# A change to a kernel

A Trainium2 kernel in Tile. Each change is traced through the code before it is run; then its result is given, and at the end why.

## The inputs

From the reference program:

~~~python
D_MODEL = 1024
BATCH = 1
SEQ = 256
DEPTH = 2
HEAD_DIM = 64
A_HEADS = 6
B_HEADS = 5
C_HEADS = 5
MIX_WIDTH = (A_HEADS + B_HEADS + C_HEADS) * HEAD_DIM
DILATED_PATTERNS = ((128, 1), (512, 4), (2048, 16))
MLA_Q_RANK = 256
MLA_KV_RANK = 128
MLA_NOPE_DIM = 64
MLA_ROPE_DIM = 32
MLA_V_DIM = HEAD_DIM
IDX_HEADS = 8
IDX_DIM = 64
IDX_ROPE_DIM = 32
TOPK_MAX = 256
D_FF = 2816
MACARON_WEIGHT = 0.5
N_BUCKETS = 32
MAX_DISTANCE = 128
ROPE_THETA = 10000.0
QBLOCK = 128
RMS_EPS = 1e-6
N_MOD = 9
NEG_INF = -1e30
IN_SPLITS = (A_HEADS * HEAD_DIM, A_HEADS * HEAD_DIM, A_HEADS * HEAD_DIM,
             MLA_Q_RANK, MLA_KV_RANK, MLA_ROPE_DIM,
             C_HEADS * HEAD_DIM, C_HEADS * HEAD_DIM, C_HEADS * HEAD_DIM,
             IDX_HEADS * IDX_DIM, IDX_DIM, IDX_HEADS)
IN_WIDTH = sum(IN_SPLITS)
kernel_name = 'hybrid_dilated_mla_dsa_macaron_adaln'
~~~

The reference program's inputs, by name, type and shape:

~~~text
x: float32 [1, 256, 1024]
c: float32 [1, 1024]
positions: int32 [1, 256]
rel_bias: float32 [32, 11]
ada_w: float32 [2, 1024, 9216]
ada_b: float32 [2, 9216]
norm_ffn1: float32 [2, 1024]
ffn1_w_gu: float32 [2, 1024, 5632]
ffn1_w_down: float32 [2, 2816, 1024]
norm_mix: float32 [2, 1024]
w_in: float32 [2, 1024, 3112]
mla_q_norm: float32 [2, 256]
mla_w_uq: float32 [2, 256, 480]
mla_kv_norm: float32 [2, 128]
mla_w_ukv: float32 [2, 128, 640]
idx_k_norm: float32 [2, 64]
w_out: float32 [2, 1024, 1024]
norm_ffn2: float32 [2, 1024]
ffn2_w_gu: float32 [2, 1024, 5632]
ffn2_w_down: float32 [2, 2816, 1024]
final_norm: float32 [1024]
~~~

## The kernel

This version passes the check below. Parts that the changes do not touch are left out, as marked.

~~~python
from contextlib import ExitStack
import numpy as np
import concourse.bass as bass
import concourse.tile as tile
from concourse import mybir
from concourse._compat import with_exitstack
from concourse.masks import make_identity
F32 = mybir.dt.float32
F32R = mybir.dt.float32r
I32 = mybir.dt.int32
AF = mybir.ActivationFunctionType
ALU = mybir.AluOpType
PSUM = bass.MemoryType.PSUM
DRAM = bass.MemoryType.DRAM
P = 128
DEPTH = 2
D = 1024
KD = D // P
T = 256
NT = T // P
DFF = 2816
NB = DFF // 256
HD = 64
AH, BH, CH = 6, 5, 5
EPS = 1e-6
HP = 400
NEG = -1e30
TOPK = T // 4
IDXH = 8
QA, KA, VA, CQ, CKV, KR, QC, KC, VC, IQ, IK, IW = (
    0, 384, 768, 1152, 1408, 1536, 1568, 1888, 2208, 2528, 3040, 3104)
IN_W = 3112
G1W = 488
SH1, SC1, G1, SH2, SC2, G2, SH3, SC3, G3 = range(9)
MOD_COLS = (SH1, SC1, SH2, SC2, SH3, SC3)
NCOLS = 8 + DEPTH * 24 + DEPTH * len(MOD_COLS) * KD
ROPE_INV = [1.0, 0.5623413324356079, 0.3162277638912201, 0.17782793939113617,
# ... lines 38 to 40 left out
BUCKET_FIRST = [0, 1, 2, 3, 4, 5, 6, 7, 8, 9, 10, 11, 12, 13, 14, 15,
                16, 19, 21, 24, 27, 31, 35, 40, 46, 52, 59, 67, 77, 87, 99, 113]
def ada_unit(l, v, i):
    return ("kc", "ada_w", l, (2 * i, 2 * i + 2), [(v * D, D)])
def gu_unit(name, l, b, side):
    if b == 0:
        return ("kc", name, l, (4 * side, 4 * side + 4), [(0, 256), (DFF, 256)])
    return ("ck", name, l, (0, KD), [(side * DFF + b * 256, 256)])
def dn_unit(name, l, b):
    return ("kc", name, l, (2 * b, 2 * b + 2), [(0, D)])
def win_unit(l, kind, ks, segs):
    return (kind, "w_in", l, ks, segs)
def wo_unit(l, c0, c1):
    return ("rows", "w_out", l, (c0, c1), [(0, D)])
def up_unit(l, part):
    return ("up", part, l, None, None)
def unit_len(u):
    kind, name, l, ks, segs = u
    if kind == "up":
        return 2 * 480 if name == "uq" else 640
    if kind == "rows":
        return 2 * D
    return (ks[1] - ks[0]) * sum(n for _, n in segs)
def unit_data(u, inp):
# ... lines 65 to 67 left out
    if kind == "up":
        return inp["mla_w_ukv"][l].reshape(P, BH, 2, HD).transpose(0, 2, 1, 3).reshape(P, -1)
    w = inp[name][l]
    if kind == "rows":
# ... lines 72 to 78 left out
def g1_units(l):
    segs = [(CQ, 384), (IK, 64), (KR, 32), (IW, 8)]
    return [win_unit(l, "kc", (0, 4), segs), win_unit(l, "kc", (4, 8), segs)]
def g2_units(l):
    return [win_unit(l, "kc", (0, 4), [(IQ, 512)]), win_unit(l, "kc", (4, 8), [(IQ, 512)])]
def c_units(l):
    return [win_unit(l, "ck", (0, 8), [(QC, 256)]), win_unit(l, "ck", (0, 8), [(QC + 256, 256)]),
            win_unit(l, "ck", (0, 8), [(QC + 512, 256)]), win_unit(l, "kc", (0, 8), [(VC + 128, 192)])]
def a_units(l):
    return [win_unit(l, "ck", (0, 8), [(QA + P * j, P), (KA + P * j, P)]) for j in range(3)]
def av_units(l):
    return [win_unit(l, "kc", (0, 4), [(VA, 384)]), win_unit(l, "kc", (4, 8), [(VA, 384)])]
WO_ORDER = [(3, 4), (5, 6), (7, 0), (1, 2)]
class Stream:
    def __init__(self):
        self.units = []
    def add(self, u):
        self.units.append(u)
def spread(n, parts, i):
    return n * (i + 1) // parts - n * i // parts
@with_exitstack
def trunk(ctx, tc, stream, x, cols, rows, positions, rel_bias, ada_b, final_norm, onehot, addc, inv, out, order):
    nc = tc.nc
    V, S, G, PE, SY = nc.vector, nc.scalar, nc.gpsimd, nc.tensor, nc.sync
    cst = ctx.enter_context(tc.tile_pool(name="cst", bufs=1))
    wk = ctx.enter_context(tc.tile_pool(name="wk", bufs=2))
    ps = ctx.enter_context(tc.tile_pool(name="ps", bufs=4, space=PSUM))
    dr = ctx.enter_context(tc.tile_pool(name="dr", bufs=1, space=DRAM))
    off = [0]
    cnt = [0]
    def nm(s):
        cnt[0] += 1
        return f"{s}_{cnt[0]}"
    def load(u, tag="raw"):
        n = unit_len(u)
        if tag == "raw":
            t = wk.tile([P, 2048], F32, tag="raw", name=nm("raw"), bufs=3)
        else:
            t = x4(nm("up"))
        SY.dma_start(t[:, :n], stream[off[0]:off[0] + P * n].rearrange("(p n) -> p n", p=P))
        off[0] += P * n
        order.append(u)
        return t
    def x4(name, dt=F32):
        return wk.tile([P, D], dt, tag="x4", name=name, bufs=9)
    def split(src, big=False):
        n = src.shape[1]
        if big:
            hi, lo = x4(nm("xhi"), F32R), x4(nm("xlo"), F32R)
        else:
            hi = wk.tile([P, 1024], F32R, tag="hi", name=nm("hi"), bufs=6)
            lo = wk.tile([P, 1024], F32R, tag="lo", name=nm("lo"), bufs=6)
        S.copy(hi[:, :n], src)
        V.tensor_sub(lo[:, :n], src, hi[:, :n].bitcast(F32))
        return hi, lo
    def split_unit(t, n, big=False):
        h = n // 2
        return [split(t[:, 0:h], big), split(t[:, h:n], big)]
    def psB():
        return ps.tile([P, 512], F32, tag="B", name=nm("pb"))
    def psA():
        return ps.tile([P, 512], F32, tag="A", name=nm("pa"))
    def mm3(o, a, b, asl, bsl, first, last):
        ah, al = a
        bh, bl = b
        PE.matmul(o, ah[asl], bh[bsl], start=first, stop=False)
        PE.matmul(o, ah[asl], bl[bsl], start=False, stop=False)
        PE.matmul(o, al[asl], bh[bsl], start=False, stop=last)
    h = []
    for t in range(NT):
        ht = cst.tile([P, D], F32, name=f"h{t}")
        h.append(ht)
    colt = cst.tile([P, NCOLS], F32, name="colt")
    SY.dma_start(colt, cols)
    pos_i = cst.tile([P, NT], I32, name="pos_i")
    SY.dma_start(pos_i, positions)
    invt = cst.tile([P, 16], F32, name="invt")
    SY.dma_start(invt, bass.AP(tensor=inv.tensor, offset=inv.offset, ap=[[0, P], [1, 16]]))
    ident = cst.tile([P, P], F32, name="ident")
    make_identity(nc, ident)
    identr = cst.tile([P, P], F32R, name="identr")
    V.tensor_copy(identr, ident)
    ones_f = wk.tile([P, T], F32, tag="sil", name="ones_f")[:, 0:P]
    V.memset(ones_f, 1.0)
    ones_c = cst.tile([P, 1], F32, name="ones_c")
    V.memset(ones_c, 1.0)
    ones_r = cst.tile([P, P], F32R, name="ones_r")
    V.tensor_copy(ones_r, ones_f)
    mhalf = cst.tile([P, 4], F32, name="mhalf")
    V.memset(mhalf, -0.5)
    invn = cst.tile([P, 3], F32, name="invn")
    for i, w in enumerate((256, 128, 64)):
        V.memset(invn[:, i:i + 1], 1.0 / w)
    cond = cst.tile([P, KD], F32, name="cond")
    S.activation(cond, colt[:, 0:8], AF.Silu)
    def rsqrt(dst, src):
        G.tensor_tensor(dst, src, mhalf[:, :src.shape[1]], op=ALU.pow)
    cosf = cst.tile([P, NT, 32], F32, name="cosf")
    sinf = cst.tile([P, NT, 32], F32, name="sinf")
    def rope_tables():
        pos = cst.tile([P, NT], F32, name="pos")
        V.tensor_copy(pos, pos_i)
        a = cst.tile([P, NT, 16], F32, name="rt_a")
        k = cst.tile([P, NT, 16], F32, name="rt_k")
        kh = cst.tile([P, NT, 16], F32, name="rt_kh")
        kl = cst.tile([P, NT, 16], F32, name="rt_kl")
        for t in range(NT):
            V.tensor_scalar(a[:, t], invt, pos[:, t:t + 1], None, op0=ALU.mult)
        magic = 1.5 * 2.0 ** 23
        two_pi = 2.0 * np.pi
        def bits(v, n):
            e = np.floor(np.log2(abs(v)))
            q = 2.0 ** (e - n + 1)
            return float(np.round(v / q) * q)
# ... lines 193 to 196 left out
        V.tensor_scalar(k, k, magic, None, op0=ALU.add)
        V.tensor_scalar(k, k, -magic, None, op0=ALU.add)
        V.tensor_scalar(kh, k, 1.0 / 4096.0, None, op0=ALU.mult)
        V.tensor_scalar(kh, kh, magic, None, op0=ALU.add)
        V.tensor_scalar(kh, kh, -magic, None, op0=ALU.add)
        V.tensor_scalar(kh, kh, 4096.0, None, op0=ALU.mult)
# ... lines 203 to 208 left out
        V.tensor_tensor(kl, a, k, op=ALU.max)
# ... lines 210 to 214 left out
    nbias = AH + CH + 1
    biasm = cst.tile([P, nbias, T], F32, name="biasm")
    def bias_tables():
        rb = cst.tile([32, nbias], F32, name="rb")
        V.memset(rb, 0.0)
        G.dma_start(rb[:, 0:AH + CH], rel_bias)
        oh = wk.tile([P, D], F32, tag="tok", name="oh")
# ... lines 222 to 225 left out
        g = wk.tile([P, D], F32, tag="tok", name="gtab")
        G.dma_start(g[0:nbias, 512:1024], addc)
        V.tensor_add(g[0:nbias, 0:512], p[0:nbias, :], g[0:nbias, 512:1024])
        scr = dr.tile([nbias, 512], F32, name="scr")
        G.dma_start(scr, g[0:nbias, 0:512])
        flip = wk.tile([P, T], F32, tag="sil", name="flip")[:, 0:P]
        G.memset(flip, 0.0)
        G.affine_select(out=flip, in_=flip, compare_op=ALU.not_equal, fill=1.0, base=-(P - 1),
                        pattern=[[1, P]], channel_multiplier=1)
        src = scr[:, :]
        for q in range(nbias // 4):
            s = wk.tile([P, D], F32, tag="tok", name=nm("brev"))
# ... lines 238 to 243 left out
    class Ada:
        def __init__(self, l, v):
            self.l, self.v, self.i = l, v, 0
            self.acc = None
# ... lines 248 to 266 left out
        def finish(self):
            l, v, acc = self.l, self.v, self.acc
            if v in (G1, G2, G3):
                hi, lo = split(acc)
                g = wk.tile([P, D], F32, tag="gate", name=nm("gate"), bufs=1)
# ... lines 272 to 282 left out
            m = wk.tile([P, KD], F32, tag="modc", name=nm("modc"), bufs=8)
# ... lines 284 to 292 left out
    class Jobs:
        def __init__(self, jobs, parts):
            self.q = [Ada(*j) for j in jobs]
            self.n = 4 * len(jobs)
            self.parts, self.i = parts, 0
        def run(self):
            for _ in range(spread(self.n, self.parts, self.i)):
                self.q[0].step()
                if self.q[0].i == 4:
                    self.q.pop(0)
            self.i += 1
    def rstd_of(t, z):
        ss = wk.tile([P, 4], F32, tag="ss", name=nm("ss"), bufs=4)
        for j in range(2):
            js = slice(j * 512, (j + 1) * 512)
            S.activation(z[:, js], h[t][:, js], AF.Square, scale=1.0 / 32.0, accum_out=ss[:, j:j + 1])
        V.scalar_tensor_tensor(ss[:, 2:3], ss[:, 0:1], EPS, ss[:, 1:2], op0=ALU.add, op1=ALU.add)
        rsqrt(ss[:, 3:4], ss[:, 2:3])
        return ss[:, 3:4]
    def norm_a(t, bank=None):
        z = wk.tile([P, D], F32, tag="tok", name=nm("z"))
# ... lines 314 to 326 left out
    def norm_b(t, nT, z, pp, a, sh):
        for j in range(2):
            for c in range(4):
                k = 4 * j + c
                o = z[:, k * P:(k + 1) * P]
                if j == 0:
                    V.tensor_scalar(o, pp[j][:, c * P:(c + 1) * P], a[:, k:k + 1], sh[:, k:k + 1],
                                    op0=ALU.mult, op1=ALU.add)
                else:
                    S.activation(o, pp[j][:, c * P:(c + 1) * P], AF.Identity, bias=sh[:, k:k + 1], scale=a[:, k:k + 1])
            zz = z[:, j * 512:(j + 1) * 512].rearrange("p (c t) -> p c t", c=4)
            hs = nT[0][:, 4 * j:4 * j + 4, t * P:(t + 1) * P]
            S.copy(hs, zz)
            V.tensor_sub(nT[1][:, 4 * j:4 * j + 4, t * P:(t + 1) * P], zz, hs.bitcast(F32))
    def norm(l, vsc, vsh, early=None):
        nT = [wk.tile([P, KD, T], F32R, tag=f"nT{i}", name=nm("nT"), bufs=1) for i in range(2)]
        def one(t):
            with tc.high_priority(offset=HP):
                z, pp = norm_a(t) if early is None else early[t]
                norm_b(t, nT, z, pp, mods[l, vsc], mods[l, vsh])
        return nT, [lambda t=t: one(t) for t in range(NT)]
    def residual(t, j, acc, g):
        z = wk.tile([P, T * 2], F32, tag="rz", name=nm("rz"))
        js = slice(j * 512, (j + 1) * 512)
        with tc.high_priority(offset=HP):
            V.tensor_tensor(z, acc[t][j], g[:, js], op=ALU.mult)
            V.tensor_add(h[t][:, js], h[t][:, js], z)
    def rowacc(acc, t, js_, a, w, first, last):
        ts_ = slice(t * P, (t + 1) * P)
        for x, y in ((0, 0), (0, 1), (1, 0)):
            for j in js_:
                PE.matmul(acc[t][j], a[x][:, ts_], w[y][:, j * 512:(j + 1) * 512],
                          start=first and x + y == 0, stop=last and x == 1)
    def chunk_tile():
        return (wk.tile([P, T], F32R, tag="chh", name=nm("chh"), bufs=6),
                wk.tile([P, T], F32R, tag="chl", name=nm("chl"), bufs=6))
    def ffn(l, wgu, wdn, nT, norm_fns, jobs, gate_v, first=False):
        acc = [[None, None], [None, None]]
        skew = 2
        gu_units_, dn_units_, act = {}, {}, {}
        def get_gu(b):
            if b not in gu_units_:
                gg = split_unit(load(gu_unit(wgu, l, b, 0)), 2048)
                uu = split_unit(load(gu_unit(wgu, l, b, 1)), 2048)
                gu_units_[b] = (gg, uu)
            return gu_units_[b]
        def gu_mm(p, f):
            gg, uu = get_gu(f // 2)
            for w, o in ((gg[f % 2], 0), (uu[f % 2], 256)):
                for k in range(KD):
                    mm3(p[:, o:o + T], w, (nT[0][:, k], nT[1][:, k]), (slice(None), slice(k * P, (k + 1) * P)),
                        slice(None), k == 0, k == KD - 1)
        def gu_rows(t):
            p = psB()
            ws = [w for side in get_gu(0) for w in side]
            for k in range(KD):
                a = [n[:, k, t * P:(t + 1) * P] for n in nT]
                cs = slice((k % 2) * 512, (k % 2 + 1) * 512)
                mm3(p, a, ws[k // 2], slice(None), (slice(None), cs), k == 0, k == KD - 1)
            sil = wk.tile([P, T], F32, tag="sil", name=nm("sil"))
            S.activation(sil, p[:, 0:256], AF.Silu)
            pr = wk.tile([P, T], F32, tag="pr", name=nm("pr"))
            V.tensor_tensor(pr, sil, p[:, 256:512], op=ALU.mult)
            return pr
        def gu_act(p, f):
            sil = wk.tile([P, T], F32, tag="sil", name=nm("sil"))
            S.activation(sil, p[:, 0:256], AF.Silu)
            pr = wk.tile([P, T], F32, tag="pr", name=nm("pr"))
            V.tensor_tensor(pr, sil, p[:, 256:512], op=ALU.mult)
            ch = chunk_tile()
            S.copy(ch[0], pr)
            V.tensor_sub(ch[1], pr, ch[0].bitcast(F32))
            act[f] = ch
        def down(f, t, js_):
            rowacc(acc, t, js_, act[f], dn_units_[f // 2][f % 2], f == 0, f == 2 * NB - 1)
        for t in range(NT):
            norm_fns[t]()
        pr = [gu_rows(t) for t in range(NT)]
        for f in range(2):
            p = psB()
            for t in range(NT):
                PE.transpose(p[:, t * P:(t + 1) * P], pr[t][:, f * P:(f + 1) * P], ident)
            act[f] = chunk_tile()
            S.copy(act[f][0], p[:, 0:T])
            V.tensor_sub(act[f][1], p[:, 0:T], act[f][0].bitcast(F32))
        for b in range(NB):
            get_gu(b)
            for f in (2 * b, 2 * b + 1):
                if b:
                    p = psB()
                    gu_mm(p, f)
                    with tc.high_priority(offset=HP):
                        gu_act(p, f)
            dn_units_[b] = split_unit(load(dn_unit(wdn, l, b)), 2048, b >= NB - skew)
            jobs.run()
            if b == 6 and first:
                bias_tables()
                rope_tables()
            if b == 1:
                for t in range(NT):
                    for j in range(2):
                        acc[t][j] = psA()
            for bd in ([NB - skew - 1] if b == NB - 1 else [b - 1] if 1 <= b < NB - skew else []):
                for f in (2 * bd, 2 * bd + 1):
                    for t in range(NT):
                        down(f, t, range(2))
        for t in range(NT):
            for j in range(2):
                for f in range(2 * (NB - skew), 2 * NB):
                    down(f, t, [j])
                residual(t, j, acc, mods[l, gate_v])
    def rope_inplace(xv, t, g):
        ta = wk.tile([P, T], F32, tag="sil", name=nm("ta"))
        tb = wk.tile([P, T], F32, tag="pr", name=nm("tb"))
        t1 = ta[:, 0:32 * g].rearrange("p (g d) -> p g d", g=g)
        t2 = tb[:, 0:32 * g].rearrange("p (g d) -> p g d", g=g)
        V.tensor_tensor(t1, xv, cosf[:, t, None, :].to_broadcast([P, g, 32]), op=ALU.mult)
        V.tensor_tensor(t2[:, :, 0:16], xv[:, :, 16:32], sinf[:, t, None, 0:16].to_broadcast([P, g, 16]), op=ALU.mult)
        V.tensor_tensor(t2[:, :, 16:32], xv[:, :, 0:16], sinf[:, t, None, 16:32].to_broadcast([P, g, 16]), op=ALU.mult)
        V.tensor_add(xv, t1, t2)
    def mixer(l, nT, norm_fns, jobs):
        sl = slice(None)
        gains = wk.tile([P, 448], F32, tag="gains", name=nm("gains"), bufs=1)
        SY.dma_start(gains, bass.AP(tensor=rows.tensor, offset=rows.offset + l * 448, ap=[[0, P], [1, 448]]))
        def tok_proj(p, t, ws, w0, width):
            k = 0
            nk = sum(n for _, n in ws)
            for w, n in ws:
                for i in range(n):
                    a = (nT[0][:, k, t * P:(t + 1) * P], nT[1][:, k, t * P:(t + 1) * P])
                    wv = w0(i)
                    PE.matmul(p, a[0], w[0][:, wv], start=(k == 0), stop=False)
                    PE.matmul(p, a[0], w[1][:, wv], start=False, stop=False)
                    PE.matmul(p, a[1], w[0][:, wv], start=False, stop=(k == nk - 1))
                    k += 1
        def kc_split(units):
            ws = []
            for u in units:
                n = unit_len(u)
                nk = u[3][1] - u[3][0]
                for w in split_unit(load(u), n):
                    ws.append((w, nk // 2))
            return ws, n // nk
        def tok_full(t, units_ws, width):
            p = psA()
            tok_proj(p[:, 0:width], t, units_ws, lambda i: slice(i * width, (i + 1) * width), width)
            return p
        norm_fns[0]()
        w1, wd1 = kc_split(g1_units(l))
        kn, iw = [], []
        ikr, cqk = [], []
        norm_fns[1]()
        for t in range(NT):
            p = tok_full(t, w1, wd1)
            st = wk.tile([P, 12], F32, tag="st", name=nm("st"), bufs=2)
            cc = wk.tile([P, 488], F32, tag="cc", name=nm("cc"), bufs=2)
            for i, (a, b) in enumerate(((0, 256), (256, 384), (384, 448))):
                S.activation(cc[:, a:b], p[:, a:b], AF.Square, accum_out=st[:, i:i + 1])
            V.tensor_tensor(st[:, 3:6], st[:, 0:3], invn, op=ALU.mult)
            V.tensor_scalar(st[:, 6:9], st[:, 3:6], EPS, None, op0=ALU.add)
            rsqrt(st[:, 9:12], st[:, 6:9])
            for i, (a, b) in enumerate(((0, 256), (256, 384), (384, 448))):
                V.scalar_tensor_tensor(cc[:, a:b], p[:, a:b], st[:, 9 + i:10 + i], gains[:, a:b],
                                       op0=ALU.mult, op1=ALU.mult)
            S.copy(cc[:, 448:480], p[:, 448:480])
            S.activation(cc[:, 480:488], p[:, 480:488], AF.Copy, scale=float(IDXH ** -0.5 * HD ** -0.5))
            rope_inplace(bass.AP(tensor=cc.tensor, offset=cc[:, 384:385].offset, ap=[cc[:, 384:385].ap[0], [64, 2], [1, 32]]), t, 2)
            cqk.append(cc)
            rep = wk.tile([P, T], F32, tag="sil", name=nm("rep"))[:, 0:P].rearrange("p (a b) -> p a b", a=2)
            V.tensor_copy(rep, cc[:, None, 384:448].to_broadcast([P, 2, HD]))
            ikr.append(rep)
        w2, wd2 = kc_split(g2_units(l))
        tok = []
        for t in range(NT):
            tk = wk.tile([P, D], F32, tag="tok", name=nm("iqq"))
            p = tok_full(t, w2, wd2)
            S.copy(tk[:, 0:512], p)
            rope_inplace(tk[:, 0:512].rearrange("p (g d) -> p g d", g=8)[:, :, 0:32], t, 8)
            tok.append(tk)
        uq = load(up_unit(l, "uq"), "acc")
        ukv = load(up_unit(l, "ukv"), "acc")
        c4 = x4(nm("cT"))
        cT = c4[:, 0:768].rearrange("p (c t) -> p c t", c=3)
        ikT = c4[:, 768:1024]
        for t in range(NT):
            ts_ = slice(t * P, (t + 1) * P)
            p = psB()
            for i in range(3):
                PE.transpose(p[:, i * P:(i + 1) * P], cqk[t][:, i * P:(i + 1) * P], ident)
            PE.transpose(p[:, 384:512], ikr[t].rearrange("p a b -> p (a b)"), ident)
            S.copy(cT[:, :, ts_], p[:, 0:384].rearrange("p (c t) -> p c t", c=3))
            V.tensor_copy(ikT[:, ts_], p[:, 384:512])
        iqT = x4(nm("iqT")).rearrange("p (c t) -> p c t", c=4)
        for t in range(NT):
            p = psB()
            for i in range(4):
                PE.transpose(p[:, i * P:(i + 1) * P], tok[t][:, i * P:(i + 1) * P], ident)
            S.copy(iqT[:, :, t * P:(t + 1) * P], p.rearrange("p (c t) -> p c t", c=4))
        work = wk.tile([P, 384], F32, tag="work", name=nm("work"), bufs=1)
        msk = wk.tile([P, 384], F32R, tag="msk", name=nm("msk"), bufs=1)
        causal = biasm[:, nbias - 1, :]
        for hh in range(IDXH):
            hs = slice((hh % 2) * 64, (hh % 2) * 64 + 64)
            p = psB()
            PE.matmul(p[:, 0:128], iqT[hs, hh // 2, 0:128], ikT[hs, 0:128], start=True, stop=True)
            PE.matmul(p[:, 128:384], iqT[hs, hh // 2, 128:256], ikT[hs, 0:256], start=True, stop=True)
            rel = wk.tile([P, 384], F32, tag="neg", name=nm("rel"), bufs=2)
            S.activation(rel, p[:, 0:384], AF.Relu)
            for t, (a, b) in enumerate(((0, 128), (128, 384))):
                other = causal[:, 128:256] if t == 0 else causal
                V.scalar_tensor_tensor(work[:, a:b], rel[:, a:b], cqk[t][:, 480 + hh:481 + hh],
                                       other if hh == 0 else work[:, a:b], op0=ALU.mult, op1=ALU.add)
        m8 = wk.tile([P, 2, 8], F32, tag="m8", name=nm("m8"), bufs=1)
        for r in range(TOPK // 8):
            for t, (a, b) in enumerate(((0, 128), (128, 384))):
                V.max(m8[:, t], work[:, a:b])
                V.match_replace(work[:, a:b], m8[:, t], work[:, a:b], -3.4e38)
        V.tensor_scalar(msk, work, -3.2e38, -(2.0 ** 100), op0=ALU.is_gt, op1=ALU.mult)
        ktok, vB = [], x4(nm("vB"))[:, 0:768].rearrange("p (t c) -> p t c", t=NT)
        for t in range(NT):
            ts_ = slice(t * P, (t + 1) * P)
            p = psA()
            for i in range(2):
                PE.matmul(p[:, 0:480], cT[:, i, ts_], uq[:, i * 480:(i + 1) * 480], start=(i == 0), stop=(i == 1))
            S.activation(tok[t][:, 512:992], p[:, 0:480], AF.Copy, scale=float(96 ** -0.5))
            rope_inplace(tok[t][:, 512:992].rearrange("p (g d) -> p g d", g=BH)[:, :, 64:96], t, BH)
            kt = wk.tile([P, 480], F32, tag="ktok", name=nm("ktok"), bufs=2)
            ktv = kt.rearrange("p (g d) -> p g d", g=BH)
            p = psA()
            PE.matmul(p[:, 0:320], cT[:, 2, ts_], ukv[:, 0:320], start=True, stop=True)
            S.copy(ktv[:, :, 0:64], p[:, 0:320].rearrange("p (g d) -> p g d", g=BH))
            p = psA()
            PE.matmul(p[:, 0:320], cT[:, 2, ts_], ukv[:, 320:640], start=True, stop=True)
            S.copy(vB[:, t, 0:320], p[:, 0:320])
            V.tensor_copy(ktv[:, :, 64:96], cqk[t][:, None, 448:480].to_broadcast([P, BH, 32]))
            ktok.append(kt)
        def wchunk(p, w, c0):
            for k in range(KD):
                mm3(p[:, c0:c0 + 256], w, (nT[0][:, k], nT[1][:, k]), (sl, slice(k * P, (k + 1) * P)), sl,
                    k == 0, k == KD - 1)
        def qk_tiles():
            return [c for n in ("q", "k") for x in [x4(nm(n))] for c in (x[:, 0:256], x[:, 256:512], x[:, 512:768])]
        cu = c_units(l)
        cw = []
        for u in cu[:3]:
            cw += split_unit(load(u), 2048)
        qkC = qk_tiles()
        for i in range(5):
            p = psA()
            wchunk(p, cw[i], 0)
            if i < 2:
                S.activation(qkC[i], p[:, 0:256], AF.Copy, scale=0.125)
                continue
            for half in range(2):
                src = p[half * 64:half * 64 + 64, 0:256]
                s = 2 * i + half
                if s < CH:
                    S.activation(qkC[s // 2][(s % 2) * 64:(s % 2) * 64 + 64, :], src, AF.Copy, scale=0.125)
                else:
                    j = s - CH
                    V.tensor_copy(qkC[3 + j // 2][(j % 2) * 64:(j % 2) * 64 + 64, :], src)
        cv = [(w, 4) for w in split_unit(load(cu[3]), 8 * 192)]
        vC = x4(nm("vC"))[:, 0:768].rearrange("p (t c) -> p t c", t=NT)
        for t in range(NT):
            p = psA()
            tok_proj(p[:, 0:128], t, [(cw[5], 8)], lambda i: slice(i * 128, (i + 1) * 128), 128)
            tok_proj(p[:, 128:320], t, cv, lambda i: slice(i * 192, (i + 1) * 192), 192)
            S.copy(vC[:, t, 0:320], p[:, 0:320])
        otok = []
        def head(qT, kT, v, hv, bias, use_mask, hout):
            p = psB()
            PE.matmul(p[:, 0:128], qT[:, 0:128], kT[:, 0:128], start=True, stop=not use_mask)
            if use_mask:
                PE.matmul(p[:, 0:128], identr, msk[:, 0:128], start=False, stop=True)
            PE.matmul(p[:, 128:384], qT[:, 128:256], kT[:, 0:256], start=True, stop=not use_mask)
            if use_mask:
                PE.matmul(p[:, 128:384], identr, msk[:, 128:384], start=False, stop=True)
            neg = wk.tile([P, 384], F32, tag="neg", name=nm("neg"), bufs=2)
            sm = wk.tile([P, 6], F32, tag="sm", name=nm("sm"), bufs=4)
            for t, (a, b) in enumerate(((0, 128), (128, 384))):
                V.tensor_tensor_reduce(out=neg[:, a:b], in0=p[:, a:b], in1=bias[:, 128:256] if t == 0 else bias,
                                       op0=ALU.add, op1=ALU.min, scale=-1.0, scalar=3.0e38, accum_out=sm[:, t:t + 1])
            pe = wk.tile([P, 384], F32, tag="pe", name=nm("pe"), bufs=2)
            for t, (a, b) in enumerate(((0, 128), (128, 384))):
                S.activation(pe[:, a:b], neg[:, a:b], AF.Exp, bias=sm[:, t:t + 1], scale=-1.0,
                             accum_out=sm[:, 2 + t:3 + t])
            V.reciprocal(sm[:, 4:6], sm[:, 2:4])
            pt = psB()
            for i in range(3):
                PE.transpose(pt[:, i * P:(i + 1) * P], pe[:, i * P:(i + 1) * P], ident)
            pT = wk.tile([P, 384], F32, tag="pT", name=nm("pT"), bufs=2)
            if hout % 2:
                S.copy(pT, pt[:, 0:384])
            else:
                V.tensor_copy(pT, pt[:, 0:384])
            hv = slice(hv * HD, (hv + 1) * HD)
            PE.matmul(p[:, 384:448], pT[:, 0:128], v[:, 0, hv], start=True, stop=True)
            PE.matmul(p[:, 448:512], pT[:, 128:256], v[:, 0, hv], start=True, stop=False)
            PE.matmul(p[:, 448:512], pT[:, 256:384], v[:, 1, hv], start=False, stop=True)
            if not otok:
                for t in range(NT):
                    otok.append(wk.tile([P, D], F32, tag="tok", name=nm("otok")))
            for t in range(NT):
                V.tensor_scalar(otok[t][:, hout * HD:(hout + 1) * HD], p[:, 384 + t * HD:448 + t * HD],
                                sm[:, 4 + t:5 + t], None, op0=ALU.mult)
        qkB = []
        for hh in range(BH):
            p = psB()
            for t in range(NT):
                PE.transpose(p[0:96, t * P:(t + 1) * P], tok[t][:, 512 + hh * 96:512 + (hh + 1) * 96], ident)
                PE.transpose(p[0:96, 256 + t * P:256 + (t + 1) * P], ktok[t][:, hh * 96:(hh + 1) * 96], ident)
            qk = wk.tile([96, 512], F32, tag="qkB", name=nm("qkB"), bufs=3)
            S.copy(qk, p[0:96, :])
            qkB.append(qk)
        au = a_units(l)
        qkA = qk_tiles()
        def a_chunk(j):
            w = split_unit(load(au[j]), 2048)
            if j < 2:
                jobs.run()
            p = psA()
            wchunk(p, w[0], 0)
            wchunk(p, w[1], 256)
            S.activation(qkA[j], p[:, 0:256], AF.Copy, scale=0.125)
            V.tensor_copy(qkA[3 + j], p[:, 256:512])
        def headB(i):
            head(qkB[i][:, 0:256], qkB[i][:, 256:512], vB, i, causal, False, AH + i)
        def headC(i):
            hs = slice((i % 2) * 64, (i % 2) * 64 + 64)
            head(qkC[i // 2][hs, :], qkC[3 + i // 2][hs, :], vC, i, biasm[:, AH + i, :], True, AH + BH + i)
        def headA(i):
            hs = slice((i % 2) * 64, (i % 2) * 64 + 64)
            head(qkA[i // 2][hs, :], qkA[3 + i // 2][hs, :], vA, i, biasm[:, i, :], False, i)
        a_chunk(0)
        headB(0)
        headB(1)
        a_chunk(1)
        headB(2)
        headB(3)
        a_chunk(2)
        headB(4)
        headC(0)
        av, wda = kc_split(av_units(l))
        vA = x4(nm("vA"))[:, 0:768].rearrange("p (t c) -> p t c", t=NT)
        for t in range(NT):
            p = tok_full(t, av, wda)
            S.copy(vA[:, t, :], p[:, 0:384])
        for i in range(1, CH):
            headC(i)
        acc = [[psA() for _ in range(2)] for _ in range(NT)]
        seq = [c for pr in WO_ORDER for c in pr]
        oT, wo = {}, {}
        def prep(ci):
            c = seq[ci]
            if ci % 2 == 0:
                u = wo_unit(l, *WO_ORDER[ci // 2])
                wo[ci], wo[ci + 1] = split_unit(load(u), 2048, ci == 6)
            p = psB()
            for t in range(NT):
                PE.transpose(p[:, t * P:(t + 1) * P], otok[t][:, c * P:(c + 1) * P], ident)
            chn = chunk_tile()
            S.copy(chn[0], p[:, 0:256])
            V.tensor_sub(chn[1], p[:, 0:256], chn[0].bitcast(F32))
            oT[ci] = chn
        def wout(ci, t, js_):
            rowacc(acc, t, js_, oT[ci], wo[ci], ci == 0, ci == 7)
        for ci in range(5):
            headA(ci)
            prep(ci)
            for t in range(NT):
                wout(ci, t, range(2))
        headA(5)
        for ci in range(5, 8):
            prep(ci)
        for t in range(NT):
            for j in range(2):
                for ci in (5, 6, 7):
                    wout(ci, t, [j])
                residual(t, j, acc, mods[l, G2])
    start = Jobs([(0, SC1), (0, SH1)], 2)
    start.run()
    for t in range(NT):
        SY.dma_start(h[t], x[t * P:(t + 1) * P, :])
    early = [norm_a(t, psA) for t in range(NT)]
    start.run()
    plan = {(0, 1): [(0, G1), (0, SC2), (0, SH2), (0, SC3)], (0, 2): [(0, SH3), (0, G2)],
            (0, 3): [(0, G3), (1, SC1), (1, SH1), (1, SC2), (1, SH2)],
            (1, 1): [(1, G1), (1, SC3), (1, SH3)], (1, 2): [(1, G2)], (1, 3): [(1, G3)]}
    for l in range(DEPTH):
# ... lines 716 to 721 left out
        ffn(l, "ffn2_w_gu", "ffn2_w_down", nT, fns, Jobs(plan[l, 3], NB), G3)
    fn = x4("fn")
    SY.dma_start(fn, bass.AP(tensor=final_norm.tensor, offset=final_norm.offset, ap=[[0, P], [1, D]]))
    for t in range(NT):
        z = wk.tile([P, D], F32, tag="tok", name=nm("fz"))
        r = rstd_of(t, z)
        for j in range(2):
            js = slice(j * 512, (j + 1) * 512)
            V.scalar_tensor_tensor(z[:, js], h[t][:, js], r, fn[:, js], op0=ALU.mult, op1=ALU.mult)
            SY.dma_start(out[t * P:(t + 1) * P, js], z[:, js])
def shape_tables():
    i = np.arange(512)
    d = 255 - i
    bucket = np.searchsorted(np.asarray(BUCKET_FIRST), np.maximum(d, 0), side="right") - 1
    onehot = ((bucket[None, :] == np.arange(32)[:, None]) & (d >= 0)[None, :]).astype(np.float32)
    cnt = (d >= 0) * ((d <= 128).astype(int) + (d % 4 == 0) + (d % 16 == 0))
    la = np.where(cnt > 0, np.log(np.maximum(cnt, 1)), NEG).astype(np.float32)
    lc = np.where(d >= 0, 0.0, NEG).astype(np.float32)
    return onehot, np.stack([la] * AH + [lc] * (CH + 1))
def build(order, arrays, out_shape):
    import concourse.bacc as bacc
    nc = bacc.Bacc("TRN2", target_bir_lowering=False, num_devices=1)
    aps = {n: nc.dram_tensor(f"in_{n}_dram", s, mybir.dt.from_np(np.dtype(t)), kind="ExternalInput").ap()
           for n, (s, t) in arrays.items()}
    o = nc.dram_tensor("out_0_dram", out_shape, F32, kind="ExternalOutput").ap()
    with tile.TileContext(nc, schedule_with_timeline_sim=True) as tc:
        trunk(tc, aps["stream"], aps["x"], aps["cols"], aps["rows"], aps["positions"], aps["rel_bias"],
              aps["ada_b"], aps["final_norm"], aps["onehot"], aps["addc"], aps["inv"], o, order)
    return nc
_STREAM_LEN = DEPTH * (D * 9 * D + 2 * (D * 2 * DFF + DFF * D) + D * IN_W + D * D + 256 * 480 + 128 * 640)
# ... lines 752 to 782 left out
~~~

## The check

Each version is built for the chip and then run in the instruction-level simulator with its race detector on. The run must end, and the outputs must be finite and agree with the reference within bounds. A version can fail by a data race, a semaphore race, a deadlock, NaN or inf, wrong values, a read of memory that it has not written, or a refusal by the build. The simulator fills memory that was never written with NaN and refuses most reads of bytes that still belong to an earlier tile. Tile gives a tile its slot at its first write; tiles of one tag take their slots in the order in which the code first writes them, while other ready work may be reordered; a deadlock over slots is found when the kernel is built.

## Change 1, to the kernel above

~~~diff
--- before.py
+++ after.py
@@ -88,7 +88,7 @@
     return [win_unit(l, "ck", (0, 8), [(QA + P * j, P), (KA + P * j, P)]) for j in range(3)]
 def av_units(l):
     return [win_unit(l, "kc", (0, 4), [(VA, 384)]), win_unit(l, "kc", (4, 8), [(VA, 384)])]
-WO_ORDER = [(3, 4), (5, 6), (7, 0), (1, 2)]
+WO_ORDER = [(0, 1), (2, 3), (4, 5), (6, 7)]
 class Stream:
     def __init__(self):
         self.units = []
@@ -435,15 +435,16 @@
                 for f in range(2 * (NB - skew), 2 * NB):
                     down(f, t, [j])
                 residual(t, j, acc, mods[l, gate_v])
-    def rope_inplace(xv, t, g):
-        ta = wk.tile([P, T], F32, tag="sil", name=nm("ta"))
-        tb = wk.tile([P, T], F32, tag="pr", name=nm("tb"))
+    def rope_inplace(xv, t, g, eng=None, tags=("sil", "pr")):
+        E = eng or V
+        ta = wk.tile([P, T], F32, tag=tags[0], name=nm("ta"))
+        tb = wk.tile([P, T], F32, tag=tags[1], name=nm("tb"))
         t1 = ta[:, 0:32 * g].rearrange("p (g d) -> p g d", g=g)
         t2 = tb[:, 0:32 * g].rearrange("p (g d) -> p g d", g=g)
-        V.tensor_tensor(t1, xv, cosf[:, t, None, :].to_broadcast([P, g, 32]), op=ALU.mult)
-        V.tensor_tensor(t2[:, :, 0:16], xv[:, :, 16:32], sinf[:, t, None, 0:16].to_broadcast([P, g, 16]), op=ALU.mult)
-        V.tensor_tensor(t2[:, :, 16:32], xv[:, :, 0:16], sinf[:, t, None, 16:32].to_broadcast([P, g, 16]), op=ALU.mult)
-        V.tensor_add(xv, t1, t2)
+        E.tensor_tensor(t1, xv, cosf[:, t, None, :].to_broadcast([P, g, 32]), op=ALU.mult)
+        E.tensor_tensor(t2[:, :, 0:16], xv[:, :, 16:32], sinf[:, t, None, 0:16].to_broadcast([P, g, 16]), op=ALU.mult)
+        E.tensor_tensor(t2[:, :, 16:32], xv[:, :, 0:16], sinf[:, t, None, 16:32].to_broadcast([P, g, 16]), op=ALU.mult)
+        E.tensor_tensor(xv, t1, t2, op=ALU.add)
     def mixer(l, nT, norm_fns, jobs):
         sl = slice(None)
         gains = wk.tile([P, 448], F32, tag="gains", name=nm("gains"), bufs=1)
@@ -522,26 +523,27 @@
             for i in range(4):
                 PE.transpose(p[:, i * P:(i + 1) * P], tok[t][:, i * P:(i + 1) * P], ident)
             S.copy(iqT[:, :, t * P:(t + 1) * P], p.rearrange("p (c t) -> p c t", c=4))
+        causal = biasm[:, nbias - 1, :]
         work = wk.tile([P, 384], F32, tag="work", name=nm("work"), bufs=1)
         msk = wk.tile([P, 384], F32R, tag="msk", name=nm("msk"), bufs=1)
-        causal = biasm[:, nbias - 1, :]
-        for hh in range(IDXH):
-            hs = slice((hh % 2) * 64, (hh % 2) * 64 + 64)
-            p = psB()
-            PE.matmul(p[:, 0:128], iqT[hs, hh // 2, 0:128], ikT[hs, 0:128], start=True, stop=True)
-            PE.matmul(p[:, 128:384], iqT[hs, hh // 2, 128:256], ikT[hs, 0:256], start=True, stop=True)
-            rel = wk.tile([P, 384], F32, tag="neg", name=nm("rel"), bufs=2)
-            S.activation(rel, p[:, 0:384], AF.Relu)
-            for t, (a, b) in enumerate(((0, 128), (128, 384))):
-                other = causal[:, 128:256] if t == 0 else causal
-                V.scalar_tensor_tensor(work[:, a:b], rel[:, a:b], cqk[t][:, 480 + hh:481 + hh],
-                                       other if hh == 0 else work[:, a:b], op0=ALU.mult, op1=ALU.add)
-        m8 = wk.tile([P, 2, 8], F32, tag="m8", name=nm("m8"), bufs=1)
-        for r in range(TOPK // 8):
-            for t, (a, b) in enumerate(((0, 128), (128, 384))):
-                V.max(m8[:, t], work[:, a:b])
-                V.match_replace(work[:, a:b], m8[:, t], work[:, a:b], -3.4e38)
-        V.tensor_scalar(msk, work, -3.2e38, -(2.0 ** 100), op0=ALU.is_gt, op1=ALU.mult)
+        def index_scores():
+            for hh in range(IDXH):
+                hs = slice((hh % 2) * 64, (hh % 2) * 64 + 64)
+                p = psB()
+                PE.matmul(p[:, 0:128], iqT[hs, hh // 2, 0:128], ikT[hs, 0:128], start=True, stop=True)
+                PE.matmul(p[:, 128:384], iqT[hs, hh // 2, 128:256], ikT[hs, 0:256], start=True, stop=True)
+                rel = wk.tile([P, 384], F32, tag="neg", name=nm("rel"), bufs=2)
+                S.activation(rel, p[:, 0:384], AF.Relu)
+                for t, (a, b) in enumerate(((0, 128), (128, 384))):
+                    other = causal[:, 128:256] if t == 0 else causal
+                    V.scalar_tensor_tensor(work[:, a:b], rel[:, a:b], cqk[t][:, 480 + hh:481 + hh],
+                                           other if hh == 0 else work[:, a:b], op0=ALU.mult, op1=ALU.add)
+            m8 = wk.tile([P, 2, 8], F32, tag="m8", name=nm("m8"), bufs=1)
+            for r in range(TOPK // 8):
+                for t, (a, b) in enumerate(((0, 128), (128, 384))):
+                    V.max(m8[:, t], work[:, a:b])
+                    V.match_replace(work[:, a:b], m8[:, t], work[:, a:b], -3.4e38)
+            V.tensor_scalar(msk, work, -3.2e38, -(2.0 ** 100), op0=ALU.is_gt, op1=ALU.mult)
         ktok, vB = [], x4(nm("vB"))[:, 0:768].rearrange("p (t c) -> p t c", t=NT)
         for t in range(NT):
             ts_ = slice(t * P, (t + 1) * P)
@@ -549,7 +551,7 @@
             for i in range(2):
                 PE.matmul(p[:, 0:480], cT[:, i, ts_], uq[:, i * 480:(i + 1) * 480], start=(i == 0), stop=(i == 1))
             S.activation(tok[t][:, 512:992], p[:, 0:480], AF.Copy, scale=float(96 ** -0.5))
-            rope_inplace(tok[t][:, 512:992].rearrange("p (g d) -> p g d", g=BH)[:, :, 64:96], t, BH)
+            rope_inplace(tok[t][:, 512:992].rearrange("p (g d) -> p g d", g=BH)[:, :, 64:96], t, BH, G, ("pra", "prb"))
             kt = wk.tile([P, 480], F32, tag="ktok", name=nm("ktok"), bufs=2)
             ktv = kt.rearrange("p (g d) -> p g d", g=BH)
             p = psA()
@@ -558,7 +560,7 @@
             p = psA()
             PE.matmul(p[:, 0:320], cT[:, 2, ts_], ukv[:, 320:640], start=True, stop=True)
             S.copy(vB[:, t, 0:320], p[:, 0:320])
-            V.tensor_copy(ktv[:, :, 64:96], cqk[t][:, None, 448:480].to_broadcast([P, BH, 32]))
+            G.tensor_copy(ktv[:, :, 64:96], cqk[t][:, None, 448:480].to_broadcast([P, BH, 32]))
             ktok.append(kt)
         def wchunk(p, w, c0):
             for k in range(KD):
@@ -568,15 +570,15 @@
             return [c for n in ("q", "k") for x in [x4(nm(n))] for c in (x[:, 0:256], x[:, 256:512], x[:, 512:768])]
         cu = c_units(l)
         cw = []
-        for u in cu[:3]:
-            cw += split_unit(load(u), 2048)
         qkC = qk_tiles()
-        for i in range(5):
+        def c_chunk(i):
+            if i % 2 == 0:
+                cw.extend(split_unit(load(cu[i // 2]), 2048))
             p = psA()
             wchunk(p, cw[i], 0)
             if i < 2:
                 S.activation(qkC[i], p[:, 0:256], AF.Copy, scale=0.125)
-                continue
+                return
             for half in range(2):
                 src = p[half * 64:half * 64 + 64, 0:256]
                 s = 2 * i + half
@@ -584,16 +586,16 @@
                     S.activation(qkC[s // 2][(s % 2) * 64:(s % 2) * 64 + 64, :], src, AF.Copy, scale=0.125)
                 else:
                     j = s - CH
-                    V.tensor_copy(qkC[3 + j // 2][(j % 2) * 64:(j % 2) * 64 + 64, :], src)
-        cv = [(w, 4) for w in split_unit(load(cu[3]), 8 * 192)]
-        vC = x4(nm("vC"))[:, 0:768].rearrange("p (t c) -> p t c", t=NT)
-        for t in range(NT):
-            p = psA()
-            tok_proj(p[:, 0:128], t, [(cw[5], 8)], lambda i: slice(i * 128, (i + 1) * 128), 128)
-            tok_proj(p[:, 128:320], t, cv, lambda i: slice(i * 192, (i + 1) * 192), 192)
-            S.copy(vC[:, t, 0:320], p[:, 0:320])
+                    S.copy(qkC[3 + j // 2][(j % 2) * 64:(j % 2) * 64 + 64, :], src)
+        def c_values():
+            cv = [(w, 4) for w in split_unit(load(cu[3]), 8 * 192)]
+            for t in range(NT):
+                p = psA()
+                tok_proj(p[:, 0:128], t, [(cw[5], 8)], lambda i: slice(i * 128, (i + 1) * 128), 128)
+                tok_proj(p[:, 128:320], t, cv, lambda i: slice(i * 192, (i + 1) * 192), 192)
+                S.copy(vC[:, t, 0:320], p[:, 0:320])
         otok = []
-        def head(qT, kT, v, hv, bias, use_mask, hout):
+        def head(qT, kT, v, hv, bias, use_mask, hout, ptbank=psB):
             p = psB()
             PE.matmul(p[:, 0:128], qT[:, 0:128], kT[:, 0:128], start=True, stop=not use_mask)
             if use_mask:
@@ -611,14 +613,11 @@
                 S.activation(pe[:, a:b], neg[:, a:b], AF.Exp, bias=sm[:, t:t + 1], scale=-1.0,
                              accum_out=sm[:, 2 + t:3 + t])
             V.reciprocal(sm[:, 4:6], sm[:, 2:4])
-            pt = psB()
+            pt = ptbank()
             for i in range(3):
                 PE.transpose(pt[:, i * P:(i + 1) * P], pe[:, i * P:(i + 1) * P], ident)
             pT = wk.tile([P, 384], F32, tag="pT", name=nm("pT"), bufs=2)
-            if hout % 2:
-                S.copy(pT, pt[:, 0:384])
-            else:
-                V.tensor_copy(pT, pt[:, 0:384])
+            S.copy(pT, pt[:, 0:384])
             hv = slice(hv * HD, (hv + 1) * HD)
             PE.matmul(p[:, 384:448], pT[:, 0:128], v[:, 0, hv], start=True, stop=True)
             PE.matmul(p[:, 448:512], pT[:, 128:256], v[:, 0, hv], start=True, stop=False)
@@ -629,51 +628,33 @@
             for t in range(NT):
                 V.tensor_scalar(otok[t][:, hout * HD:(hout + 1) * HD], p[:, 384 + t * HD:448 + t * HD],
                                 sm[:, 4 + t:5 + t], None, op0=ALU.mult)
-        qkB = []
-        for hh in range(BH):
+        qkB = {}
+        def qk_headB(hh):
             p = psB()
             for t in range(NT):
                 PE.transpose(p[0:96, t * P:(t + 1) * P], tok[t][:, 512 + hh * 96:512 + (hh + 1) * 96], ident)
                 PE.transpose(p[0:96, 256 + t * P:256 + (t + 1) * P], ktok[t][:, hh * 96:(hh + 1) * 96], ident)
             qk = wk.tile([96, 512], F32, tag="qkB", name=nm("qkB"), bufs=3)
             S.copy(qk, p[0:96, :])
-            qkB.append(qk)
+            qkB[hh] = qk
         au = a_units(l)
         qkA = qk_tiles()
         def a_chunk(j):
             w = split_unit(load(au[j]), 2048)
-            if j < 2:
-                jobs.run()
             p = psA()
             wchunk(p, w[0], 0)
             wchunk(p, w[1], 256)
             S.activation(qkA[j], p[:, 0:256], AF.Copy, scale=0.125)
-            V.tensor_copy(qkA[3 + j], p[:, 256:512])
+            S.copy(qkA[3 + j], p[:, 256:512])
         def headB(i):
-            head(qkB[i][:, 0:256], qkB[i][:, 256:512], vB, i, causal, False, AH + i)
+            head(qkB[i][:, 0:256], qkB[i][:, 256:512], vB, i, causal, False, AH + i, psA)
         def headC(i):
             hs = slice((i % 2) * 64, (i % 2) * 64 + 64)
             head(qkC[i // 2][hs, :], qkC[3 + i // 2][hs, :], vC, i, biasm[:, AH + i, :], True, AH + BH + i)
         def headA(i):
             hs = slice((i % 2) * 64, (i % 2) * 64 + 64)
-            head(qkA[i // 2][hs, :], qkA[3 + i // 2][hs, :], vA, i, biasm[:, i, :], False, i)
-        a_chunk(0)
-        headB(0)
-        headB(1)
-        a_chunk(1)
-        headB(2)
-        headB(3)
-        a_chunk(2)
-        headB(4)
-        headC(0)
-        av, wda = kc_split(av_units(l))
-        vA = x4(nm("vA"))[:, 0:768].rearrange("p (t c) -> p t c", t=NT)
-        for t in range(NT):
-            p = tok_full(t, av, wda)
-            S.copy(vA[:, t, :], p[:, 0:384])
-        for i in range(1, CH):
-            headC(i)
-        acc = [[psA() for _ in range(2)] for _ in range(NT)]
+            head(qkA[i // 2][hs, :], qkA[3 + i // 2][hs, :], vA, i, biasm[:, i, :], False, i, psA)
+        acc = [[None, None], [None, None]]
         seq = [c for pr in WO_ORDER for c in pr]
         oT, wo = {}, {}
         def prep(ci):
@@ -690,12 +671,36 @@
             oT[ci] = chn
         def wout(ci, t, js_):
             rowacc(acc, t, js_, oT[ci], wo[ci], ci == 0, ci == 7)
-        for ci in range(5):
-            headA(ci)
+        a_chunk(0)
+        for i in range(BH):
+            qk_headB(i)
+            headB(i)
+            if i == 1:
+                a_chunk(1)
+            if i == 3:
+                a_chunk(2)
+        index_scores()
+        av, wda = kc_split(av_units(l))
+        vA = x4(nm("vA"))[:, 0:768].rearrange("p (t c) -> p t c", t=NT)
+        for t in range(NT):
+            p = tok_full(t, av, wda)
+            S.copy(vA[:, t, :], p[:, 0:384])
+        for i in range(AH):
+            headA(i)
+            if i < 5:
+                c_chunk(i)
+            if i < 2:
+                jobs.run()
+        vC = x4(nm("vC"))[:, 0:768].rearrange("p (t c) -> p t c", t=NT)
+        c_values()
+        for t in range(NT):
+            for j in range(2):
+                acc[t][j] = psA()
+        for ci in range(CH):
+            headC(ci)
             prep(ci)
             for t in range(NT):
                 wout(ci, t, range(2))
-        headA(5)
         for ci in range(5, 8):
             prep(ci)
         for t in range(NT):
~~~

### Trace

1. The diff, hunk by hunk.
 - `WO_ORDER`: indices into `otok` and `w_out` rows.
 - `rope_inplace`: engine and scratch-tag arguments; `tensor_add` becomes `tensor_tensor(op=ALU.add)`.
 - `index_scores()`: index matmuls, `work`, `m8`, `msk`, tag `neg` and bank tag `B` become a deferred function.
 - Rope of the B queries: GpSimd, new tags `pra`, `prb`.
 - Rope part of the keys: `G.tensor_copy` into `ktok`.
 - `c_chunk`, `c_values`: deferred C projections; tags `raw`, `hi`, `lo`, `x4`, `A`.
 - `head`: `pt` from `ptbank()`; copies moved to ScalarE.
 - `qk_headB`: per-head transposes; tag `qkB`, bank tag `B`.
 - `a_chunk`: `jobs.run()` removed, k copy on ScalarE.
 - Tail: new order B, index, A, C; `acc` is allocated before the C heads; `otok` is still created in the first head.

2. `WO_ORDER` as (0,1)…(6,7). `seq` is 0..7 and `prep(ci)` transposes `otok` columns `c*128`. Output heads are A 0..5, B 6..10, C 11..15. At `headC(0)` followed by `prep(0)`, columns 0 and 1 of `seq` need heads 0..3, all A. `prep(5)` needs heads 10 and 11, `prep(7)` heads 14 and 15; C4 is head 15, done before `prep(7)`. `prep(4)` needs heads 8, 9, both B. The index order closes.

3. GpSimd operands. `xv` is `tok[t][:, 512:992]`, the tables are `cosf`/`sinf`, the scratch is SBUF. `G.tensor_copy` reads `cqk` in SBUF. None is in PSUM, which GpSimd cannot reach. `cqk[t]` columns 448:480 are written by `S.copy` and the earlier rope. Legal, and each byte is written earlier in code.

4. Do the new tags fit? `tags=("pra", "prb")` each take `[P, T]` F32 = 1024 bytes, and `wk` has `bufs=2`, so growth is 2 × 2 × 1024 = 4096 bytes per partition. No tag was dropped: `sil` and `pr` remain in use, and `neg`, `work`, `msk`, `m8` remain. The total needs adding up.

5. `cst`, in bytes with 32-byte padding: `h` 8192, `colt` 152 × 4 = 608, `pos_i` 32, `invt` 64, `ident` 512, `identr` 512, `ones_c` 32, `ones_r` 512, `mhalf` 32, `invn` 32, `cond` 32, `cosf` 256, `sinf` 256, `pos` 32, four `rt_` tiles 512, `biasm` 12 × 256 × 4 = 12288, `rb` 64. Sum 23968.

6. `wk`, old tags:
 - `raw` 24576, `x4` 36864, `hi` 24576, `lo` 24576: 110592.
 - `sil` 2048, `pr` 2048, `tok` 8192, `gate` 4096: 126976.
 - `modc` 256, `ss` 128, `nT0` and `nT1` 16384: 143744.
 - `rz` 4096, `chh` and `chl` 12288: 160128.
 - `gains` 1792, `st` 128, `cc` 3904: 165952.
 - `work` 1536, `msk` 1536, `neg` 3072, `m8` 64: 172160.
 - `ktok` 3840, `sm` 128, `pe` 3072, `pT` 3072, `qkB` 6144: 188416.

 Old total: 188416 + 23968 = 212384. The Trainium skill's SBUF page gives 224 KiB per partition less 16 KiB of descriptor scratch, about 208 KiB = 212992. The old kernel leaves 608 bytes, which agrees with its passing and with `ones_f` being borrowed from tag `sil`. The lines left out can only add to the total.

7. New total: 212384 + 4096 = 216480, above 212992 by 3488. The page says "≈208 KiB", so the exact limit carries a small uncertainty; a limit 3.4 KiB higher would be needed. On the stated figure, `wk` does not fit.

8. Do the moved B heads deadlock too? Tag `tok` has 2 slots, held by `tok[0]` and `tok[1]`, whose last readers are the transposes in `qk_headB(4)`. `otok[0]` and `otok[1]`, same tag, are first written at the end of `headB(0)`: `V.tensor_scalar(otok[t][:, hout * HD:...], p[:, 384 + ...])`. So that write waits for `qk_headB(4)`.

9. Bank tag `B` has 4 slots, written in order qk0, h0, qk1, h1, qk2, h2, qk3, h3, qk4, h4. Each qk bank frees after `S.copy(qk, p[0:96, :])`. Each head bank frees only after its `otok` writes. h0, h1, h2 hold three slots, qk3 passes through the fourth, then h3 takes it. qk4 needs a bank, but all four wait for `otok`, which waits for qk4's transposes. That is a cycle. `qkB` with 3 slots does not break it: qk0 frees after the score matmuls, so progress does reach h3. `sm` with 4 slots also lets h0..h3 in.

10. Does the old order explain its own pass? There, qk0..qk4 took banks before h0, so the transposes of `tok` ended without any `otok` write. The cycle is new.

11. Other places. `x4`: before `vA`, the live tiles are `uq`, `ukv`, `c4`, `iqT`, `vB`, two of `qkA`; `ukv` and `uq` are free after the projections and `c4`, `iqT` after `index_scores`. Nine slots suffice. `msk` is written in `index_scores()` before the first `headC`. `vA` and `vC` are closures bound before `headA` and `c_values` run. `c_chunk(4)` fills `cw[5]` before `c_values`. `acc` takes all four `A` banks only at its first writes, in `wout(0, ...)`, and the C heads use `psB`; fine.

12. Order of the jobs: `jobs.run()` still runs twice, after `headA(0)` and `headA(1)`. The `step` body is left out. Loads extend `order` in code order, so the stream follows.

13. Weighing. Two build-time faults stand: 3488 bytes too many in SBUF, and the slot cycle of steps 8 and 9. The pool's space must be found before slots can be scheduled: trunk's pools are laid out by the time `trunk` returns, and scheduling happens on leaving the context. The space refusal is therefore expected to be met first. If the real limit is a few KiB higher than the stated one, the deadlock follows on every schedule. Forecast: the build refuses the kernel for lack of space, with deadlock the alternative.

Verdict before the run: the build refuses it (chance of passing: 3 in 100).

### Result

The version was refused by the build.

~~~text
ValueError: Not enough space for pool "wk" with 188 kb per partition, max_allocated=0 in MemoryType.SB. There was 184.4375 kb per partition left
  Pool allocated at kernel.py:104
  line 775, in kernel: nc = build(order, specs, (T, D))
  line 753, in build: trunk(tc, aps["stream"], aps["x"], aps["cols"], aps["rows"], aps["positions"], aps["rel_bias"],
~~~

## Trying a fix

Steps 4, 6 and 7 found it: tags `pra` and `prb` lift `wk` from 184 to the message's 188 kb, where 184.4375 were left. `sil` and `pr` can hold the GpSimd scratch. The slot cycle of steps 8 and 9 needs all `qk_headB` calls before the first `headB`.

~~~diff
--- before.py
+++ after.py
@@ -552,5 +552,5 @@
                 PE.matmul(p[:, 0:480], cT[:, i, ts_], uq[:, i * 480:(i + 1) * 480], start=(i == 0), stop=(i == 1))
             S.activation(tok[t][:, 512:992], p[:, 0:480], AF.Copy, scale=float(96 ** -0.5))
-            rope_inplace(tok[t][:, 512:992].rearrange("p (g d) -> p g d", g=BH)[:, :, 64:96], t, BH, G, ("pra", "prb"))
+            rope_inplace(tok[t][:, 512:992].rearrange("p (g d) -> p g d", g=BH)[:, :, 64:96], t, BH, G)
             kt = wk.tile([P, 480], F32, tag="ktok", name=nm("ktok"), bufs=2)
             ktv = kt.rearrange("p (g d) -> p g d", g=BH)
@@ -675,4 +675,5 @@
         for i in range(BH):
             qk_headB(i)
+        for i in range(BH):
             headB(i)
             if i == 1:
~~~

`wk` returns to 184 kb, 0.4375 below the space left. All transposes of `tok` now take their `B` banks before any head does, so the `otok` writes can get their slots. `qkB` keeps three slots; score matmuls of heads 0 and 1 free two for the last copies, while two `B` banks serve those heads. The remaining risk is a further slot cycle around the deferred C chunks and the unprinted job steps; a pass is likely. Chance of passing: 83 in 100.

The patched version passed the check.

The pass confirms that `wk` fits with the rope scratch in `sil` and `pr`, and that the whole order builds; the patched version was not run on a chip. It cures the space fault for the check. No run tested the `qk_headB` hoist alone, so the slot cycle stays a reading of the code. By that reading the try's "needs all `qk_headB` calls before the first `headB`" is too strict: `qk_headB(4)` before `headB(3)` would do, since `h0`, `h1` and `h2` hold only three of the four `B` banks. Given up are the rope's own scratch slots and the interleaving of `qk_headB` with `headB`. No printed place needs the same mending.

## Why change 1 failed

The build places a pool only if its tags, each at its largest tile times `bufs`, fit the space left in each partition. Before the change, the rope of the B queries ran on VectorE with its scratch in `sil` and `pr`, and `wk` fitted with 448 bytes to spare.

For the second fault, read from the code, the rule is that tiles of one tag take slots in code order, and a slot frees only after its tile's last use, here by its last reader. All five transpose groups used to come before the first head, which protected `otok`.

On a chip. The build refuses this version, so no program exists and nothing reaches a chip.

The trace in hindsight. The forecast was right; steps 4 to 7 decided it.

Step 6's "leaves 608 bytes" is false: the room left by the message gives 448. Step 7's 3488 is not the overrun, nor is the same number in step 13: by the message the overrun is 3648. If 212992 is the limit, the message implies 24128 bytes outside `wk`, 160 more than step 5's printed `cst` tiles, and the printed code does not place those 160. For `wk` to fit, the room would have to be about 3.56 KiB larger, not step 7's 3.4 KiB. The message gives the room left and not the limit, so the exact value behind "≈208 KiB" stays open.

Step 13's claim that space comes before slot scheduling rested on the builder's order; the traceback bears it out here. The cycle of steps 8 and 9 follows from the code but was never met in a run: the refusal came first, and the patched version does not have it.

To carry over. When a change adds pool tags to a nearly full SBUF pool, multiply each by its `bufs` and compare the pool's byte total with the room left. When it moves a tile's last readers behind a later tile of the same tag, walk the slots for a cycle.
